# Shared high/low operand tile for the normalised activations, and a two-matmul form of the split-precision GEMM for part of the second FFN layer

A Trainium2 kernel in Tile, reviewed for correctness before it was run.

## The reference

~~~python
import math
import jax, jax.numpy as jnp
from jax import lax
import numpy as np
D_MODEL = 1024
BATCH = 1
SEQ = 256
DEPTH = 2
N_MIXERS = 2
N_HEADS = 8
HEAD_DIM = D_MODEL // N_HEADS
ATTN_WIDTH = N_HEADS * HEAD_DIM
BLOCK = 256
TOPK_BLOCKS = 3
QUERY_CHUNK = 32
CONV_WIDTH = 3
D_FF = int(math.ceil((8 * D_MODEL / 3) / 256) * 256)
N_ATTN_LAYERS = (DEPTH + 1) // 2
N_CONV_LAYERS = DEPTH // 2
EPS = 1e-6
kernel_name = "hybrid_moba_shortconv_adaln"
def rms_norm(x, gain):
    xf = x.astype(jnp.float32)
    y = xf * lax.rsqrt(jnp.mean(xf * xf, axis=-1, keepdims=True) + EPS)
    return (y * gain.astype(jnp.float32)).astype(x.dtype)
def modulate(x, gain, shift, scale):
    return rms_norm(x, gain) * (1 + scale[:, None, :]) + shift[:, None, :]
def moba_attention(h, w_qkv, w_o, q_gain, k_gain):
    B, S, _ = h.shape
    qkv = (h @ w_qkv).reshape(B, S, 3, N_HEADS, HEAD_DIM).transpose(2, 0, 3, 1, 4)
    q = rms_norm(qkv[0], q_gain) * (HEAD_DIM ** -0.5)
    k = rms_norm(qkv[1], k_gain)
    v = qkv[2]
    n_blocks = -(-S // BLOCK)
    pad = n_blocks * BLOCK - S
    kp = jnp.pad(k, ((0, 0), (0, 0), (0, pad), (0, 0)))
    vp = jnp.pad(v, ((0, 0), (0, 0), (0, pad), (0, 0)))
    k_blocks = kp.reshape(B, N_HEADS, n_blocks, BLOCK, HEAD_DIM)
    v_blocks = vp.reshape(B, N_HEADS, n_blocks, BLOCK, HEAD_DIM)
    k_mean = jnp.mean(k_blocks.astype(jnp.float32), axis=3).astype(k.dtype)
    n_sel = min(TOPK_BLOCKS, n_blocks)
    bi = jnp.arange(B)[:, None, None, None]
    hi = jnp.arange(N_HEADS)[None, :, None, None]
    blk_ids = jnp.arange(n_blocks)
    def chunk(ci):
        q0 = ci * QUERY_CHUNK
        nb = q0 // BLOCK
        qc = lax.dynamic_slice_in_dim(q, q0, QUERY_CHUNK, axis=2)
        k_own = lax.dynamic_slice_in_dim(kp, nb * BLOCK, BLOCK, axis=2)
        v_own = lax.dynamic_slice_in_dim(vp, nb * BLOCK, BLOCK, axis=2)
        route = jnp.einsum('bhqd,bhnd->bhqn', qc, k_mean).astype(jnp.float32)
        route = jnp.where(blk_ids < nb, route, -jnp.inf)
        _, idx = lax.top_k(route, n_sel)
        k_sel = k_blocks[bi, hi, idx]
        v_sel = v_blocks[bi, hi, idx]
        qpos = q0 + jnp.arange(QUERY_CHUNK)
        kpos = nb * BLOCK + jnp.arange(BLOCK)
        s_own = jnp.einsum('bhqd,bhkd->bhqk', qc, k_own).astype(jnp.float32)
        s_own = jnp.where(kpos[None, :] <= qpos[:, None], s_own, -jnp.inf)
        s_sel = jnp.einsum('bhqd,bhqjkd->bhqjk', qc, k_sel).astype(jnp.float32)
        slot_ok = jnp.arange(n_sel) < nb
        s_sel = jnp.where(slot_ok[:, None], s_sel, -jnp.inf)
        s_sel = s_sel.reshape(B, N_HEADS, QUERY_CHUNK, n_sel * BLOCK)
        p = jax.nn.softmax(jnp.concatenate([s_own, s_sel], axis=-1), axis=-1).astype(v.dtype)
        p_own = p[..., :BLOCK]
        p_sel = p[..., BLOCK:].reshape(B, N_HEADS, QUERY_CHUNK, n_sel, BLOCK)
        return (jnp.einsum('bhqk,bhkd->bhqd', p_own, v_own)
                + jnp.einsum('bhqjk,bhqjkd->bhqd', p_sel, v_sel))
    o = lax.map(chunk, jnp.arange(S // QUERY_CHUNK))
    o = o.transpose(1, 0, 3, 2, 4).reshape(B, S, ATTN_WIDTH)
    return o @ w_o
def short_conv(h, w_in, conv_w, w_out):
    S = h.shape[1]
    b_gate, c_gate, u = jnp.split(h @ w_in, 3, axis=-1)
    u = c_gate * u
    up = jnp.pad(u, ((0, 0), (CONV_WIDTH - 1, 0), (0, 0)))
    y = sum(conv_w[j] * up[:, j:j + S] for j in range(CONV_WIDTH))
    return (b_gate * y) @ w_out
def swiglu(h, w_gate_up, w_down):
    g, u = jnp.split(h @ w_gate_up, 2, axis=-1)
    return (jax.nn.silu(g) * u) @ w_down
def setup_inputs(seed: int = 0) -> dict:
    key = jax.random.key(seed)
    ks = jax.random.split(key, 16)
    f32 = jnp.float32
    nrm = lambda k, shape, s: (jax.random.normal(k, shape, f32) * s)
    return {
        "x": nrm(ks[0], (BATCH, SEQ, D_MODEL), 1.0),
        "c": nrm(ks[1], (BATCH, D_MODEL), 1.0),
        "w_ada": nrm(ks[2], (DEPTH, D_MODEL, 6 * D_MODEL), 0.5 * D_MODEL ** -0.5),
        "b_ada": nrm(ks[3], (DEPTH, 6 * D_MODEL), 0.02),
        "norm_mix": 1.0 + nrm(ks[4], (DEPTH, D_MODEL), 0.02),
        "norm_ffn": 1.0 + nrm(ks[5], (DEPTH, D_MODEL), 0.02),
        "w_qkv": nrm(ks[6], (N_ATTN_LAYERS, D_MODEL, 3 * ATTN_WIDTH), D_MODEL ** -0.5),
        "w_o": nrm(ks[7], (N_ATTN_LAYERS, ATTN_WIDTH, D_MODEL), ATTN_WIDTH ** -0.5),
        "q_gain": 1.0 + nrm(ks[8], (N_ATTN_LAYERS, HEAD_DIM), 0.02),
        "k_gain": 1.0 + nrm(ks[9], (N_ATTN_LAYERS, HEAD_DIM), 0.02),
        "w_in": nrm(ks[10], (N_CONV_LAYERS, D_MODEL, 3 * D_MODEL), D_MODEL ** -0.5),
        "conv_w": nrm(ks[11], (N_CONV_LAYERS, CONV_WIDTH, D_MODEL), CONV_WIDTH ** -0.5),
        "w_out": nrm(ks[12], (N_CONV_LAYERS, D_MODEL, D_MODEL), D_MODEL ** -0.5),
        "w_gate_up": nrm(ks[13], (DEPTH, D_MODEL, 2 * D_FF), D_MODEL ** -0.5),
        "w_down": nrm(ks[14], (DEPTH, D_FF, D_MODEL), D_FF ** -0.5),
    }
def reference(x, c, w_ada, b_ada, norm_mix, norm_ffn, w_qkv, w_o, q_gain, k_gain,
              w_in, conv_w, w_out, w_gate_up, w_down):
    sc = jax.nn.silu(c)
    for i in range(DEPTH):
        mod = sc @ w_ada[i] + b_ada[i]
        sh_m, sc_m, g_m, sh_f, sc_f, g_f = jnp.split(mod, 6, axis=-1)
        h = modulate(x, norm_mix[i], sh_m, sc_m)
        j = i // N_MIXERS
        if i % N_MIXERS == 0:
            y = moba_attention(h, w_qkv[j], w_o[j], q_gain[j], k_gain[j])
        else:
            y = short_conv(h, w_in[j], conv_w[j], w_out[j])
        x = x + g_m[:, None, :] * y
        h = modulate(x, norm_ffn[i], sh_f, sc_f)
        x = x + g_f[:, None, :] * swiglu(h, w_gate_up[i], w_down[i])
    return x
_drawn_inputs = setup_inputs
def setup_inputs(seed=0):
    import zlib
    import numpy as np
    out = dict(_drawn_inputs(seed))
    spreads = {}
    factors = {'norm_mix': 4.619, 'norm_ffn': 6.491, 'q_gain': 8.0, 'k_gain': 8.0}
    for name, (base, spread) in spreads.items():
        noise = np.random.default_rng([zlib.crc32(name.encode()), seed]).standard_normal(out[name].shape)
        drawn = base * np.exp(spread * noise) if base else spread * noise
        out[name] = __import__('jax').numpy.asarray(drawn.astype(out[name].dtype))
    for name, factor in factors.items():
        out[name] = (out[name] * factor).astype(out[name].dtype)
    return out
~~~

## The kernel before

This version passed the check below.

~~~python
from contextlib import ExitStack
import concourse.bass as bass
import concourse.tile as tile
from concourse import mybir
from concourse._compat import with_exitstack
from concourse.masks import make_identity
F32 = mybir.dt.float32
F32R = mybir.dt.float32r
BF16 = mybir.dt.bfloat16
AF = mybir.ActivationFunctionType
ALU = mybir.AluOpType
AX = mybir.AxisListType
P = 128
S = 256
D = 1024
KD = D // P
H = 8
HD = 128
DEPTH = 2
D_FF = 2816
KF = D_FF // P
CW = 256
EPS = 1e-6
MASKED = -1e30
SH_M, SC_M, G_M, SH_F, SC_F, G_F = range(6)
N_COLS = DEPTH * 48 + 58 + KD
@with_exitstack
def trunk_kernel(ctx: ExitStack, tc: tile.TileContext, out_in, x_t, cols_in, scale_in, shift_in, ada_in, qk_rows, kv_in,
                 o_in, in_in, gu_in, down_in, out_f):
    nc = tc.nc
    const = ctx.enter_context(tc.tile_pool(name="const", bufs=1))
    wpool = ctx.enter_context(tc.tile_pool(name="wpool", bufs=1))
    act = ctx.enter_context(tc.tile_pool(name="act", bufs=1))
    tmp = ctx.enter_context(tc.tile_pool(name="tmp", bufs=2))
    psum = ctx.enter_context(tc.tile_pool(name="psum", bufs=1, space=bass.MemoryType.PSUM))
    def ps_gemm(name):
        return psum.tile([P, 2, CW], F32, tag="gemm", name=name, bufs=4)
    def ps_misc(name):
        return psum.tile([P, 512], F32, tag="misc", name=name, bufs=2)
    def ps_alt2(name):
        return psum.tile([P, 2, CW], F32, tag="alt", name=name, bufs=2)
    def ps_alt(name):
        return psum.tile([P, 512], F32, tag="alt", name=name, bufs=2)
    cols = const.tile([P, N_COLS], F32, name="cols")
    nc.sync.dma_start(cols, cols_in)
    b_cols, v_cols, c_cols = cols[:, :DEPTH * 48], cols[:, DEPTH * 48:N_COLS - KD], cols[:, N_COLS - KD:]
    ident = const.tile([P, P], F32, name="ident")
    make_identity(nc, ident)
    one = const.tile([P, 1], F32, name="one")
    nc.vector.memset(one, 1.0)
    one_b = const.tile([P, 1], BF16, name="one_b")
    nc.vector.memset(one_b, 1.0)
    firsts = const.tile([P, 1], F32, name="firsts")
    nc.vector.memset(firsts, 0.0)
    for g in range(4):
        nc.vector.memset(firsts[32 * g:32 * g + 1], 1.0)
    inv_d = const.tile([P, 1], F32, name="inv_d")
    nc.vector.memset(inv_d, 1.0 / D)
    eps = const.tile([P, 1], F32, name="eps")
    nc.vector.memset(eps, EPS)
    causal = const.tile([P, P], F32, name="causal")
    nc.gpsimd.memset(causal, 0.0)
    nc.gpsimd.affine_select(out=causal, in_=causal, pattern=[[-1, P]], compare_op=ALU.is_ge, fill=MASKED, base=0,
                            channel_multiplier=1)
    mask_r = const.tile([P, P], F32R, name="mask_r")
    ident_r = const.tile([P, P], F32R, name="ident_r")
    sc = const.tile([P, KD], F32, name="sc")
    def load(src, n, name):
        wf = wpool.tile([P, 8, CW], F32, tag="wf", name=name, bufs=5)
        flat = wf.rearrange("p k c -> p (k c)")[:, :n]
        nc.sync.dma_start(flat, src)
        return flat
    def prep(src, nk, name, early=False):
        wf = load(src, nk * CW, "wf_" + name).rearrange("p (k c) -> p k c", c=CW)
        wh = wpool.tile([P, 8, CW], F32R, tag="wh", name="wh_" + name, bufs=3)
        wl = wpool.tile([P, 8, CW], F32R, tag="wl", name="wl_" + name, bufs=3)
        half = nk // 2
        for a, b in ((0, half), (half, nk)):
            with tc.high_priority(400 if early and a == 0 else 0):
                nc.scalar.activation(wh[:, a:b], wf[:, a:b], AF.Copy)
                nc.vector.tensor_sub(wl[:, a:b], wf[:, a:b], wh[:, a:b].bitcast(F32))
        return wh, wl
    mod = const.tile([P, DEPTH * 48], F32, name="mod")
    c_all = const.tile([P, D], F32, name="c_all")
    def ada_sum(dst, w, name):
        t = tmp.tile([P, D], F32, tag="prod", name="prod_" + name, bufs=1)
        nc.vector.scalar_tensor_tensor(t, w, 1.0, c_all, op0=ALU.mult, op1=ALU.mult, accum_out=dst)
    def ada_piece(l, part, i):
        w = load(ada_in[l, part, i], 2 * D, f"wa_{l}_{part}_{i}").rearrange("p (n d) -> p n d", d=D)
        for n in range(2):
            ada_sum(mcol(l, part, 2 * i + n), w[:, n], f"{l}_{part}_{i}_{n}")
        if i == 3:
            m = mod[:, l * 48 + part * KD:][:, :KD]
            nc.vector.tensor_add(m, m, b_cols[:, l * 48 + part * KD:][:, :KD])
            if part in (SC_M, SC_F):
                g = v_cols[:, (0 if part == SC_M else 16) + l * KD:][:, :KD]
                nc.vector.scalar_tensor_tensor(m, m, 1.0, g, op0=ALU.add, op1=ALU.mult)
    def mcol(l, part, k):
        i = l * 48 + part * KD + k
        return mod[:, i:i + 1]
    def ada_first(m):
        return tuple(wpool.tile([P, 8, CW], F32, tag="wf", name=f"wa0_{t}{m}", bufs=5)
                     .rearrange("p k c -> p (k c)").rearrange("p (n d) -> p n d", n=2) for t in ("sh", "sc"))
    def load_first(tiles, src, k):
        nc.sync.dma_start(tiles[:, k % 2], src[k])
    def first_rows(k):
        wf = wpool.tile([P, 8, CW], F32, tag="wf", name=f"wf_qk_{k}", bufs=5)
        flat = wf.rearrange("p k c -> p (k c)")
        n = D if k else D // 2
        for cs in (slice(0, n), slice(n, D + D // 2)):
            nc.sync.dma_start(flat[:, cs], qk_rows[k][:, cs])
        return wf
    def room(tag, n, name, dtype=F32):
        size = {"al": KF * S + 16, "ah": KF * S, "zh": KD * (S + 32), "zl": KD * (S + 2)}.get(tag, KD * S)
        return act.tile([P, size], dtype, tag=tag, name=name)[:, 16 if tag == "al" else 0:][:, :n]
    def pair_rows(flat):
        return flat.rearrange("p (k s) -> p k s", s=S)
    def new_pair(tag, name, nk):
        return tuple(pair_rows(room(tag + p, nk * S, name + p, F32R)) for p in "hl")
    room("al", 1, "first_al")
    xT = act.tile([P, KD, S], F32, name="xT")
    hs = new_pair("h", "m0", KD)
    room("ah", 1, "first_ah")
    x_tok = room("zh", 2 * D, "x_tok").rearrange("p (t d) -> p t d", d=D)
    for t in range(2):
        nc.sync.dma_start(x_tok[:, t], x_t[:, t])
    shifts, scales = ada_first(0)
    load_first(scales, scale_in, 0)
    load_first(shifts, shift_in, 0)
    wf = first_rows(0)
    qg = const.tile([P, 1], F32, name="qg")
    kg = v_cols[:, 57:58]
    def conv_col(j, k):
        return v_cols[:, 32 + j * KD + k:][:, :1]
    chunks = []
    def add(key, src, nk=KD):
        chunks.append(("w", key, src, nk))
    def ada(l, part):
        return [("a", l, part, i) for i in range(4)]
    def mix(adas, ws, skip=0):
        done = 0
        for i, w in enumerate(ws):
            chunks.append(w)
            want = (len(adas) * max(i + 1 - skip, 0)) // (len(ws) - skip)
            chunks.extend(adas[done:want])
            done = want
    def w(key, src, nk=KD):
        return ("w", key, src, nk)
    qkv = []
    for n, t in ((1, "k"), (2, "v")):
        for j in range(2 if t == "k" else 0, 4):
            qkv.append(w((t, j), kv_in[n * 4 + j - 6]))
    qkv += [w(("o", j), o_in[j]) for j in range(4)]
    adas = ada(0, G_M) + ada(0, SC_F) + ada(0, SH_F)
    for i, ch in enumerate(qkv):
        chunks.append(ch)
        chunks.extend(a for a, at in zip(adas, (2, 2, 2, 2, 4, 4, 4, 4, 7, 7, 8, 8)) if at == i)
    def ffn_chunks(l):
        gu, dn = [], []
        for j in range(KF // 2):
            gu.append(w(("g", l, j), gu_in[l, j]))
            gu.append(w(("u", l, j), gu_in[l, KF // 2 + j]))
        for j in range(4):
            for i, (a, n) in enumerate(((0, 8), (8, 8), (16, 6))):
                dn.append(w(("d", l, j, i), down_in[l, j][:, a * CW:(a + n) * CW], n))
        return gu, dn
    gu, dn = ffn_chunks(0)
    mix(ada(0, G_F) + ada(1, SH_M) + ada(1, SC_M), gu, 4)
    mix(ada(1, G_M) + ada(1, SC_F), dn)
    cin = []
    for j in range(4):
        for n, t in ((1, "cg"), (2, "cu"), (0, "cb")):
            cin.append(w((t, j), in_in[n * 4 + j]))
    late = dict(zip((6, 8, 10, 12), ada(1, SH_F)))
    for i, ch in enumerate(cin + [w(("co", j), out_in[j]) for j in range(4)]):
        chunks.append(ch)
        if i in late:
            chunks.append(late[i])
    gu, dn = ffn_chunks(1)
    mix(ada(1, G_F), gu, 4)
    mix([], dn)
    ready = {}
    pos = [0]
    order = [i for i, ch in enumerate(chunks) if ch[0] == "w"]
    place = {chunks[i][1]: n for n, i in enumerate(order)}
    AHEAD = 2
    first_two = [(t, l, 0) for t in "gu" for l in range(2)] + [("cg", 0), ("cu", 0)]
    def produce(upto):
        while pos[0] < len(chunks) and pos[0] <= upto:
            ch = chunks[pos[0]]
            if ch[0] == "a":
                ada_piece(*ch[1:])
            else:
                ready[ch[1]] = prep(ch[2], ch[3], "_".join(map(str, ch[1])), ch[1] in first_two)
            pos[0] += 1
    def get(key):
        n = place[key]
        produce(order[min(n + AHEAD, len(order) - 1)])
        return ready.pop(key)
    def mm3(ps, lhs, rhs, first, last, cut=0):
        (ah, al), (bh, bl) = lhs, rhs
        nc.tensor.matmul(ps, ah, bh, start=first, stop=False, skip_group_check=True)
        nc.tensor.matmul(ps, ah, bl, start=False, stop=False, skip_group_check=True)
        for a, b in ((0, cut), (cut, S)) if cut else ((0, None),):
            nc.tensor.matmul(ps[:, a:b], al, bh[:, a:b], start=False, stop=last, skip_group_check=True)
    def feat_gemm(parts, xs, nk, cuts=()):
        cuts = list(cuts)
        xh, xl = xs
        for k in range(nk):
            for ps, (wh, wl) in parts:
                for o in range(2):
                    cs = slice(o * P, (o + 1) * P)
                    mm3(ps[:, o], (wh[:, k, cs], wl[:, k, cs]), (xh[:, k], xl[:, k]),
                        k == 0 and o == 0, k == nk - 1, cuts.pop(0) if o and k % 2 and cuts else 0)
    def tok_gemm(parts, xs, nk, between={}):
        xh, xl = xs
        for k in range(nk):
            for fn, *args in between.get(k, ()):
                fn(*args)
            for ps, (wh, wl) in parts:
                for t in range(2):
                    ts = slice(t * P, (t + 1) * P)
                    mm3(ps[:, t], (xh[:, k, ts], xl[:, k, ts]), (wh[:, k], wl[:, k]),
                        k == 0 and t == 0, k == nk - 1)
    RAW = KD * (S + 2)
    def wide_pair(name):
        flat = [room("z" + p, RAW, name + p, F32R) for p in "hl"]
        return (tuple(f[:, :KD * S].rearrange("p (k s) -> p k s", s=S) for f in flat),
                tuple(f.rearrange("p (k s) -> p k s", s=S + 2) for f in flat))
    def raw_in(pair):
        flat = [t.rearrange("p k s -> p (k s)") for t in pair]
        return tuple(f[:, KF * S - RAW:].rearrange("p (k s) -> p k s", s=S + 2) for f in flat)
    def rstd_rows(r, name):
        ps = ps_misc(name)
        for t in range(2):
            nc.tensor.transpose(ps[:, t * P:(t + 1) * P], r[:, t:t + 1].to_broadcast([P, P]), ident)
        return ps[:, :S]
    def modulated_tile(hs, l, sh, scl, rows, k, name):
        t = tmp.tile([P, S], F32, tag="t", name="t_" + name, bufs=3)
        nc.vector.scalar_tensor_tensor(t, xT[:, k], mcol(l, scl, k), rows, op0=ALU.mult, op1=ALU.mult)
        nc.scalar.activation(hs[0][:, k], t, AF.Identity, bias=mcol(l, sh, k))
        nc.vector.scalar_tensor_tensor(hs[1][:, k], t, mcol(l, sh, k), hs[0][:, k].bitcast(F32),
                                       op0=ALU.add, op1=ALU.subtract)
    def modulated(l, sh, scl, rows, name):
        hs = new_pair("h", name, KD)
        for k in range(KD):
            modulated_tile(hs, l, sh, scl, rows, k, f"{name}_{k}")
        return hs
    class Norm:
        def __init__(self, name, l, sh, scl, raw):
            self.name, self.n, self.l, self.sh, self.scl, self.raw = name, 0, l, sh, scl, raw
        def square(self, k):
            sq = tmp.tile([P, S], F32, tag="sq", name=f"sq_{self.name}_{k}", bufs=2)
            nc.scalar.activation(sq, xT[:, k], AF.Square)
            if self.n == 0:
                self.sum = sq
            elif self.n == 1:
                s = tmp.tile([P, S], F32, tag="ssum", name=f"ss_{self.name}_{k}", bufs=1)
                nc.vector.tensor_add(s, self.sum, sq)
                self.sum = s
            else:
                nc.vector.tensor_add(self.sum, self.sum, sq)
            self.n += 1
        def operand(self, k):
            rh, rl = self.raw
            a = mcol(self.l, self.scl, k)
            nc.scalar.activation(rh[:, k, :S], xT[:, k], AF.Copy, scale=a)
            nc.vector.scalar_tensor_tensor(rl[:, k, :S], xT[:, k], a, rh[:, k, :S].bitcast(F32), op0=ALU.mult,
                                           op1=ALU.subtract)
            if k == (4 if self.sh == SH_F else 0):
                i = self.l * 48 + self.sh * KD
                sh = mod[:, i:i + KD].unsqueeze(2).to_broadcast([P, KD, 2])
                nc.scalar.activation(rh[:, :, S:], sh, AF.Copy)
                nc.vector.tensor_sub(rl[:, :, S:], sh, rh[:, :, S:].bitcast(F32))
        def rstd(self):
            ps = ps_misc("ms_" + self.name)
            for t in range(2):
                ts = slice(t * P, (t + 1) * P)
                nc.tensor.matmul(ps[:, t:t + 1], self.sum[:, ts], inv_d, start=True, stop=True)
            sd = tmp.tile([P, 2], F32, tag="sd", name="sd_" + self.name)
            r = tmp.tile([P, 2], F32, tag="rs", name="rs_" + self.name)
            with tc.high_priority(400):
                nc.scalar.activation(sd, ps[:, :2], AF.Sqrt, bias=eps)
                nc.vector.reciprocal(r, sd)
            self.r = r
        def rows(self):
            rows = tmp.tile([P, S], F32, tag="rrow", name="rrow_" + self.name, bufs=1)
            rr = rstd_rows(self.r, "rr_" + self.name)
            with tc.high_priority(400):
                nc.scalar.activation(rows, rr, AF.Copy)
            return rows
    def residual(ps, l, gate, k):
        nc.vector.scalar_tensor_tensor(xT[:, k], ps, mcol(l, gate, k), xT[:, k], op0=ALU.mult, op1=ALU.add)
    def out_proj(keys, xs, l, gate, done, between={}):
        groups = [[0, 1], [2], [3]] if len(keys[0]) == 1 else [[j] for j in range(4)]
        for js in groups:
            pss = {(j, o): psum.tile([P, S], F32, tag="gemm", name=f"op_{keys[j][0][0][0]}_{l}_{j}_{o}", bufs=4)
                   for j in js for o in range(2)}
            base = 0
            total = sum(nk for _, nk in keys[0])
            for i, (_, nk) in enumerate(keys[0]):
                ws = {j: get(keys[j][i][0]) for j in js}
                tiles = [(j, o, k) for j in js for o in range(2) for k in range(nk)]
                if js[0] == 0:
                    tiles.sort(key=lambda t: t[2])
                last = None
                for j, o, k in tiles:
                    if js[0] == 0 and k != last:
                        last = k
                        for fn, *args in between.get(k, ()):
                            fn(*args)
                    wh, wl = ws[j]
                    cs = slice(o * P, (o + 1) * P)
                    mm3(pss[j, o], (wh[:, k, cs], wl[:, k, cs]), (xs[0][:, base + k], xs[1][:, base + k]),
                        base + k == 0, base + k == total - 1)
                base += nk
            with tc.high_priority(400):
                ks = [[2 * j + o] for j, o in pss]
                ks = [sum(ks, [])] if js[0] == 3 else ks
                pss = {2 * j + o: ps for (j, o), ps in pss.items()}
                for group in ks:
                    for k in group:
                        residual(pss[k], l, gate, k)
                    for fn in done:
                        for k in group:
                            fn(k)
    def split(dst, k, src, name, psum_src=False):
        nc.scalar.activation(dst[0][:, k], src, AF.Copy)
        nc.vector.tensor_sub(dst[1][:, k], src, dst[0][:, k].bitcast(F32))
    def settle(name):
        ps = ps_misc("settle_" + name)
        for i in range(2):
            nc.tensor.matmul(ps[:, i:i + 1], one_b.to_broadcast([P, P]), one_b, start=True, stop=True, skip_group_check=True)
    def raw_gemm(keys, norm, name):
        raw = norm.raw
        pss = [[psum.tile([P, S + 2], F32, tag=tag, name=f"raw_{name}_{i}{o}", bufs=n) for o in range(2)]
               for i, (tag, n) in enumerate((("gemm", 4), ("alt", 2)))]
        ws = [get(k) for k in keys]
        for k in range(KD):
            if k == 3:
                norm.rstd()
            if k == 4:
                rows = norm.rows()
                with tc.high_priority(400):
                    hs = modulated(norm.l, norm.sh, norm.scl, rows, name)
            for ps, (wh, wl) in zip(pss, ws):
                for o in range(2):
                    cs = slice(o * P, (o + 1) * P)
                    mm3(ps[o], (wh[:, k, cs], wl[:, k, cs]), (raw[0][:, k], raw[1][:, k]), k == 0, k == KD - 1)
        settle(name)
        res = []
        for i, tag in enumerate("sa"):
            y = tmp.tile([P, 2, S], F32, tag=tag, name=f"rawy_{name}_{i}")
            b = tmp.tile([P, 2], F32, tag="rawb", name=f"rawb_{name}_{i}")
            for o in range(2):
                nc.vector.tensor_copy(b[:, o:o + 1], pss[i][o][:, S:S + 1])
                nc.vector.tensor_mul(y[:, o], pss[i][o][:, :S], rows)
            res.append((y, b))
        return res[0], res[1], hs
    def ffn(l, norm, av, done):
        for j in range(KF // 2):
            if j == 0:
                (s, bs), (a, ba), hs = raw_gemm([("g", l, j), ("u", l, j)], norm, f"f{l}")
                for o in range(2):
                    nc.scalar.activation(s[:, o], s[:, o], AF.Silu, bias=bs[:, o:o + 1])
                    nc.vector.scalar_tensor_tensor(a[:, o], a[:, o], ba[:, o:o + 1], s[:, o], op0=ALU.add,
                                                   op1=ALU.mult)
            else:
                pg, pu = ps_gemm(f"pg_{l}_{j}"), ps_gemm(f"pu_{l}_{j}")
                feat_gemm([(pg, get(("g", l, j)))], hs, KD, (128, 64, 192, 96) if (l, j) == (0, 1) else ())
                feat_gemm([(pu, get(("u", l, j)))], hs, KD)
                s = tmp.tile([P, 2, S], F32, tag="s", name=f"s_{l}_{j}")
                nc.scalar.activation(s, pg, AF.Silu)
                a = tmp.tile([P, 2, S], F32, tag="a", name=f"a_{l}_{j}")
                nc.vector.tensor_mul(a, s, pu)
            split(av, slice(2 * j, 2 * j + 2), a, f"{l}_{j}")
        out_proj([[(("d", l, j, i), n) for i, n in enumerate((8, 8, 6))] for j in range(4)], av, l, G_F, done)
    def mod_sums(w, name):
        n = w.shape[1]
        ps = ps_misc("mod_ps_" + name)[:, :n * P]
        for k in range(KD):
            g = 32 * (k % 4)
            nc.tensor.matmul(ps[g:g + 32].rearrange("p (n c) -> p n c", c=P), sc[:, k:k + 1].to_broadcast([P, 32]),
                             w[:, :, k * P:(k + 1) * P], start=k < 4, stop=k >= 4, skip_group_check=True,
                             tile_position=(0, g))
        y = tmp.tile([P, 2 * P], F32, tag="t", name="mod_y_" + name, bufs=3)[:, :n * P]
        nc.scalar.activation(y, ps, AF.Copy)
        return y
    def mod_columns(y, name):
        ps = ps_misc(f"mod_c_{name}")
        n = y.shape[1] // P
        for i in range(n):
            nc.tensor.matmul(ps[:, i:i + 1], y[:, i * P:(i + 1) * P], firsts, start=True, stop=True)
        return ps[:, :n]
    def shift_columns(y, k):
        ps = mod_columns(y, f"sh{k}")
        for n in range(ps.shape[1]):
            nc.scalar.activation(mcol(0, SH_M, k + n), ps[:, n:n + 1], AF.Identity,
                                 bias=b_cols[:, SH_M * KD + k + n:][:, :1])
    def scale_of(m, k, sums):
        nc.vector.scalar_tensor_tensor(m, sums, b_one[:, k:k + 1], v_cols[:, k:k + 1], op0=ALU.add, op1=ALU.mult)
    def scale_column(w, k):
        m = mcol(0, SC_M, k)
        ada_sum(m, w, f"sc{k}")
        scale_of(m, k, m)
    def normed(k):
        t = tmp.tile([P, S], F32, tag="t", name=f"t_m0_{k}", bufs=3)
        nc.vector.scalar_tensor_tensor(t, xT[:, k], mcol(0, SC_M, k), rows0, op0=ALU.mult, op1=ALU.mult)
        return t
    def h_operand(k, t):
        nc.scalar.activation(hs[0][:, k], t, AF.Identity, bias=mcol(0, SH_M, k))
        nc.vector.scalar_tensor_tensor(hs[1][:, k], t, mcol(0, SH_M, k), hs[0][:, k].bitcast(F32),
                                       op0=ALU.add, op1=ALU.subtract)
    def w_part(wf, ops, a, b):
        wh, wl = ops
        nc.scalar.activation(wh[:, a:b], wf[:, a:b], AF.Copy)
        nc.vector.tensor_sub(wl[:, a:b], wf[:, a:b], wh[:, a:b].bitcast(F32))
    def w_operands(k, wf):
        ops = (wpool.tile([P, 8, CW], F32R, tag="wh", name=f"wh_qk_{k}", bufs=3),
               wpool.tile([P, 8, CW], F32R, tag="wl", name=f"wl_qk_{k}", bufs=3))
        w_part(wf, ops, 0, 2)
        return ops
    def operands(k, t, wf, ops):
        h_operand(k, t)
        w_part(wf, ops, 2, 4)
        w_part(wf, ops, 4, 6)
    def first_products(k, ops, js):
        wh, wl = ops
        for j in js:
            for t in range(2):
                ts = slice(t * P, (t + 1) * P)
                if j < 4:
                    lhs, rhs = (wh[:, j, ts], wl[:, j, ts]), (hs[0][:, k], hs[1][:, k])
                else:
                    lhs, rhs = (hs[0][:, k, ts], hs[1][:, k, ts]), (wh[:, j], wl[:, j])
                mm3(accs[j][:, t], lhs, rhs, k == 0 and t == 0, k == KD - 1)
    accs = [ps_gemm(f"pq_{j}") for j in range(4)] + [ps_alt2(f"pk_{j}") for j in range(2)]
    def keep_warm(n):
        ps = ps_misc("warm")
        for _ in range(n):
            nc.tensor.matmul(ps[:, :2 * P].rearrange("p (n c) -> p n c", c=P), ident_r,
                             ident_r.unsqueeze(1).to_broadcast([P, 2, P]), start=True, stop=True, skip_group_check=True)
    def turn_x(i, room):
        ps = room(f"xT_{i}").rearrange("p (k s) -> p k s", s=S)
        for k in range(2):
            for t in range(2):
                nc.tensor.transpose(ps[:, k, t * P:(t + 1) * P], x_tok[:, t, (2 * i + k) * P:][:, :P], ident)
        return ps
    with tc.manual_schedule(engines={mybir.EngineType.PE, mybir.EngineType.DVE, mybir.EngineType.Activation}):
        nc.vector.tensor_copy(ident_r, ident)
        nc.vector.tensor_copy(mask_r, causal)
        std = const.tile([P, 2], F32, name="std0")
        nc.scalar.activation(std[:, :1], eps, AF.Silu)
        keep_warm(4)
        nc.scalar.activation(sc, c_cols, AF.Silu)
        nc.scalar.activation(std[:, :1], eps, AF.Sqrt)
        b_one = const.tile([P, KD], F32, name="b_one")
        nc.vector.tensor_scalar(b_one, b_cols[:, SC_M * KD:][:, :KD], 1.0, None, op0=ALU.add)
        nc.vector.tensor_scalar(qg, v_cols[:, 56:57], HD ** -0.5, None, op0=ALU.mult)
        c_ps = [ps_alt(f"c_ps_{i}") for i in range(2)]
        for k in range(KD):
            nc.tensor.matmul(c_ps[k // 4][:, k % 4 * P:][:, :P], sc[:, k:k + 1].to_broadcast([P, P]), ident, start=True,
                             stop=True)
        keep_warm(6)
        sq = room("zl", RAW, "sq0")
        ssq = const.tile([P, 2], F32, name="ssq0")
        nc.scalar.activation(sq[:, :D], x_tok[:, 0], AF.Square, accum_out=ssq[:, 0:1])
        nc.vector.scalar_tensor_tensor(sq[:, D:2 * D], x_tok[:, 1], 1.0, x_tok[:, 1], op0=ALU.mult, op1=ALU.mult,
                                       accum_out=ssq[:, 1:2])
        for i in range(2):
            nc.scalar.activation(c_all[:, i * 512:(i + 1) * 512], c_ps[i], AF.Copy)
        nc.scalar.activation(std, ssq, AF.Sqrt, bias=eps, scale=1.0 / D)
        rstd0 = const.tile([P, 2], F32, name="rstd0")
        nc.vector.reciprocal(rstd0, std)
        x_ps = turn_x(0, ps_alt)
        nc.vector.tensor_copy(xT[:, 0:2], x_ps)
        y = mod_sums(scales[:, 0:1], "sc0")
        rr0 = rstd_rows(rstd0, "rr_0")
        rows0 = tmp.tile([P, S], F32, tag="rrow", name="rows0", bufs=1)
        nc.scalar.activation(rows0, rr0, AF.Copy)
        ps = mod_columns(y, "sc0")
        scale_of(mcol(0, SC_M, 0), 0, ps)
        y = mod_sums(shifts[:, 0:1], "sh0")
        x_ps = turn_x(1, ps_alt)
        t = normed(0)
        nc.vector.tensor_copy(xT[:, 2:4], x_ps)
        ops = w_operands(0, wf)
        shift_columns(y, 0)
        x_ps = [turn_x(i, ps_alt) for i in (2, 3)]
        operands(0, t, wf, ops)
        for i in range(2):
            nc.scalar.activation(xT[:, 4 + 2 * i:6 + 2 * i], x_ps[i], AF.Copy)
        for k in range(KD):
            n = k + 1
            if n < KD:
                if n % 2 == 0:
                    shifts, scales = ada_first(n // 2)
                    load_first(shifts, shift_in, n)
                    load_first(shifts, shift_in, n + 1)
                elif n == 1:
                    load_first(shifts, shift_in, 1)
                load_first(scales, scale_in, n)
                wf = first_rows(n)
            ja, jb = ((2, 3), (1, 2), (1, 4), (0, 3))[min(k, 3)]
            sums = n < KD and (n == 1 or n % 2 == 0)
            first_products(k, ops, range(0, ja))
            if sums:
                y = mod_sums(shifts[:, 1:2] if n == 1 else shifts, f"sh{n}")
            if n < KD:
                scale_column(scales[:, n % 2], n)
            first_products(k, ops, range(ja, jb))
            if n < KD:
                ops_n = w_operands(n, wf)
                if sums:
                    shift_columns(y, n)
                t = normed(n)
            first_products(k, ops, range(jb, 6))
            if n < KD:
                operands(n, t, wf, ops_n)
                ops = ops_n
    qT = room("ah", 2 * H * S, "qkT").rearrange("p (a h s) -> p a h s", a=2, h=H)
    vp = room("al", 2 * D + H * 3 * P, "vp")
    v_sb = vp[:, :2 * D].rearrange("p (t d) -> p t d", d=D)
    probs = vp[:, 2 * D:].rearrange("p (h s) -> p h s", s=3 * P)
    rq = const.tile([P, 2, 2, 4], F32, name="rq")
    def tok_rstd(dst, src, name):
        ss = tmp.tile([P, 4], F32, tag="ss", name="ss_" + name)
        for t in range(2):
            for h in range(2):
                sq = tmp.tile([P, HD], F32, tag="sqh", name=f"sqh_{name}_{t}{h}")
                nc.scalar.activation(sq, src[:, t, h * HD:(h + 1) * HD], AF.Square,
                                     accum_out=ss[:, 2 * t + h:2 * t + h + 1])
        sd = tmp.tile([P, 4], F32, tag="sd4", name="sd_" + name)
        nc.scalar.activation(sd, ss, AF.Sqrt, bias=eps, scale=1.0 / HD)
        nc.vector.reciprocal(dst, sd)
    turned, prob = {}, {}
    q_sq = {}
    def q_features(j, src):
        q_sq[j] = tmp.tile([P, 2, CW], F32, tag="s", name=f"qsq_{j}")
        nc.scalar.activation(q_sq[j], src, AF.Square)
        nc.vector.tensor_scalar(qT[:, 0, 2 * j:2 * j + 2], src, qg, None, op0=ALU.mult)
    def q_sums(ps, a):
        for g in range(4):
            nc.tensor.matmul(ps[32 * g:32 * g + 32, a], one.to_broadcast([P, 32]), q_sq[2 * a + g // 2][:, g % 2],
                             start=True, stop=True, skip_group_check=True, tile_position=(0, 32 * g))
    def q_rstd(src):
        y = tmp.tile([P, 2, S], F32, tag="s", name="q_y")
        nc.scalar.activation(y, src, AF.Copy)
        ps = ps_misc("q_cols")
        for a in range(2):
            for t in range(2):
                nc.tensor.transpose(ps[:, (2 * a + t) * P:][:, :P], y[:, a, t * P:(t + 1) * P], ident)
        sd = tmp.tile([P, 2, 2, 4], F32, tag="sdq", name="sd_q", bufs=1)
        nc.scalar.activation(sd, ps.rearrange("p (a t g r) -> p a t g r", a=2, t=2, r=32)[:, :, :, :, 0], AF.Sqrt,
                             bias=eps, scale=1.0 / HD)
        nc.vector.reciprocal(rq, sd)
    def to_features(j, src):
        tk = tmp.tile([P, 2, CW], F32, tag="s", name=f"tk_{j}")
        rk = tmp.tile([P, 4], F32, tag="rk", name=f"rk_{j}")
        tok_rstd(rk, src, f"{j}")
        for t in range(2):
            for h in range(2):
                cs = slice(h * HD, (h + 1) * HD)
                nc.scalar.activation(tk[:, t, cs], src[:, t, cs], AF.Copy, scale=rk[:, 2 * t + h:2 * t + h + 1])
        turned[j] = tk
    def turn(j):
        tk = turned.pop(j)
        pt = ps_misc(f"pt_{j}")
        for h in range(2):
            for t in range(2):
                nc.tensor.transpose(pt[:, h * S + t * P:][:, :P], tk[:, t, h * HD:(h + 1) * HD], ident)
        nc.scalar.activation(qT[:, 1, 2 * j:2 * j + 2], pt.rearrange("p (h s) -> p h s", s=S), AF.Copy, scale=kg)
    def softmax(h):
        q, k = qT[:, 0, h], qT[:, 1, h]
        ps = ps_alt(f"s_{h}")
        nc.tensor.matmul(ps[:, 0:P], q[:, 0:P], k[:, 0:P], start=True, stop=False, skip_group_check=True)
        nc.tensor.matmul(ps[:, P:3 * P], q[:, P:S], k, start=False, stop=False, skip_group_check=True)
        nc.tensor.matmul(ps.rearrange("p (t q) -> p t q", t=2)[:, :, :P], ident_r,
                         mask_r.unsqueeze(1).to_broadcast([P, 2, P]), start=False, stop=True, skip_group_check=True)
        mx = tmp.tile([P, 2], F32, tag="mx", name=f"mx_{h}")
        nb = tmp.tile([P, 2], F32, tag="nb", name=f"nb_{h}")
        sums = tmp.tile([P, 2], F32, tag="sums", name=f"sums_{h}")
        rs = tmp.tile([P, 2], F32, tag="rsm", name=f"rsm_{h}")
        pr = tmp.tile([P, 3 * P], F32, tag="a", name=f"pr_{h}")
        spans = (slice(0, P), slice(P, 3 * P))
        for t, sp in enumerate(spans):
            nc.vector.reduce_max(mx[:, t:t + 1], ps[:, sp], axis=AX.X)
        r = rq[:, h // 4, :, h % 4]
        nc.vector.scalar_tensor_tensor(nb, mx, -1.0, r, op0=ALU.mult, op1=ALU.mult)
        for t, sp in enumerate(spans):
            nc.scalar.activation(pr[:, sp], ps[:, sp], AF.Exp, bias=nb[:, t:t + 1], scale=r[:, t:t + 1],
                                 accum_out=sums[:, t:t + 1])
        nc.vector.reciprocal(rs, sums)
        for t, sp in enumerate(spans):
            nc.scalar.activation(pr[:, sp], pr[:, sp], AF.Copy, scale=rs[:, t:t + 1])
        prob[h] = pr
    def turn_probs(h):
        pr = prob.pop(h)
        pt = ps_misc(f"prt_{h}")
        for i in range(3):
            nc.tensor.transpose(pt[:, i * P:(i + 1) * P], pr[:, i * P:(i + 1) * P], ident)
        nc.scalar.activation(probs[:, h], pt[:, :3 * P], AF.Copy)
    ov, _ = wide_pair("ov")
    def mix_values(h):
        po = ps_misc(f"po_{h}")
        cs = slice(h * HD, (h + 1) * HD)
        nc.tensor.matmul(po[:, :S], v_sb[:, 0, cs], probs[:, h, :S], start=True, stop=False)
        nc.tensor.matmul(po[:, P:S], v_sb[:, 1, cs], probs[:, h, S:], start=False, stop=True)
        split(ov, h, po[:, :S], f"o{h}")
    ahead = get(("k", 2))
    for j in range(3):
        q_features(j, accs[j])
    q_ps = ps_misc("q_sums").rearrange("p (a s) -> p a s", s=S)
    q_sums(q_ps, 0)
    q_features(3, accs[3])
    q_sums(q_ps, 1)
    q_rstd(q_ps)
    for j in range(2):
        to_features(j, accs[4 + j])
    plan = {}
    points = [[2, 2], [2, 6], [3, 2], [3, 6], [4, 2], [4, 6], [5, 2], [5, 5], [6, 0], [6, 3], [6, 5]]
    plan[0, 4] = [(turn, 0)]
    for i, at in enumerate(points):
        plan[tuple(at)] = [(fn, n) for fn, n, ok in ((mix_values, i - 3, 0 <= i - 3), (turn_probs, i - 2, 0 <= i - 2 < 8),
                                                     (turn, i + 1, i < 3), (softmax, i, i < 8)) if ok]
    def between(g):
        return {k: plan[g, k] for k in range(KD) if (g, k) in plan}
    for j in range(2, 4):
        pk = ps_gemm(f"pk_{j}")
        tok_gemm([(pk, ahead if j == 2 else get(("k", j)))], hs, KD, between(j - 2))
        to_features(j, pk)
    for j in range(4):
        pv = ps_gemm(f"pv_{j}")
        tok_gemm([(pv, get(("v", j)))], hs, KD, between(2 + j))
        nc.scalar.activation(v_sb[:, :, j * CW:(j + 1) * CW], pv, AF.Copy)
    av = new_pair("a", "a0", KF)
    n0 = Norm("n0", 0, SH_F, SC_F, raw_in(av))
    out_proj([[(("o", j), KD)] for j in range(4)], ov, 0, G_M, (n0.square, n0.operand), between(6))
    zv, zraw = wide_pair("zv")
    n1 = Norm("n1", 1, SH_M, SC_M, zraw)
    ffn(0, n0, av, (n1.square, n1.operand))
    ups = [act.tile([P, 2, S + 2], F32, tag=f"up{i}", name=f"up{i}") for i in range(2)]
    for u in ups:
        nc.vector.memset(u[:, :, 0:2], 0.0)
    for j in range(4):
        up = ups[j % 2]
        if j == 0:
            (cg, bc), (cu, bu), hs = raw_gemm([("cg", j), ("cu", j)], n1, "m1")
            for o in range(2):
                nc.scalar.activation(cg[:, o], cg[:, o], AF.Identity, bias=bc[:, o:o + 1])
                nc.vector.scalar_tensor_tensor(up[:, o, 2:], cu[:, o], bu[:, o:o + 1], cg[:, o], op0=ALU.add,
                                               op1=ALU.mult)
        else:
            pc, pu = ps_gemm(f"pc_{j}"), ps_gemm(f"pu_{j}")
            feat_gemm([(pc, get(("cg", j)))], hs, KD)
            feat_gemm([(pu, get(("cu", j)))], hs, KD)
            cg = tmp.tile([P, 2, S], F32, tag="s", name=f"cg_{j}")
            nc.scalar.activation(cg, pc, AF.Copy)
            with tc.high_priority(400):
                nc.vector.tensor_mul(up[:, :, 2:], cg, pu)
        pb = (ps_alt2 if j else ps_gemm)(f"pb_{j}")
        feat_gemm([(pb, get(("cb", j)))], hs, KD, () if j else (128, 64, 192, 96))
        y = tmp.tile([P, 2, S], F32, tag="a", name=f"y_{j}")
        with tc.high_priority(400):
            for o in range(2):
                k = 2 * j + o
                nc.scalar.activation(y[:, o], up[:, o, 0:S], AF.Copy, scale=conv_col(0, k))
            for i in (1, 2):
                for o in range(2):
                    nc.vector.scalar_tensor_tensor(y[:, o], up[:, o, i:i + S], conv_col(i, 2 * j + o), y[:, o],
                                                   op0=ALU.mult, op1=ALU.add)
        z = tmp.tile([P, 2, S], F32, tag="s", name=f"z_{j}")
        with tc.high_priority(400):
            nc.vector.tensor_mul(z, y, pb)
            split(zv, slice(2 * j, 2 * j + 2), z, f"z{j}")
    av = new_pair("a", "a1", KF)
    n2 = Norm("n2", 1, SH_F, SC_F, raw_in(av))
    out_proj([[(("co", j), KD)] for j in range(4)], zv, 1, G_M, (n2.square, n2.operand))
    def store(k):
        if k >= KD - 2:
            nc.sync.dma_start(out_f[:, k], xT[:, k])
        elif k % 2:
            nc.sync.dma_start(out_f[:, k - 1:k + 1], xT[:, k - 1:k + 1])
    ffn(1, n2, av, (store,))
def _lay_out(inputs):
    import numpy as np
    a = {k: np.asarray(v) for k, v in inputs.items()}
    def feats(v):
        return v.reshape(-1, P).T
    def chunks(w):
        k, j = w.shape[0] // P, w.shape[1] // CW
        return w.reshape(k, P, j, CW).transpose(2, 1, 0, 3).reshape(j, P, k * CW)
    ada = a["w_ada"].reshape(DEPTH, D, 6, KD, P)
    turned = ada.transpose(0, 2, 3, 4, 1)
    qkv = a["w_qkv"][0]
    def sums(part):
        return ada[0, :, part].reshape(KD, P, KD, P).transpose(2, 1, 0, 3).reshape(KD, P, D)
    return {
        "out": chunks(a["w_out"][0]),
        "x_tok": a["x"][0].reshape(2, P, D).transpose(1, 0, 2),
        "cols": np.concatenate([feats(a[n]) for n in ("b_ada", "norm_mix", "norm_ffn", "conv_w", "q_gain", "k_gain", "c")],
                               axis=1),
        "scale": np.concatenate([sums(SC_M)[:1], turned[0, SC_M, 1:]]),
        "shift": sums(SH_M),
        "ada": turned.reshape(DEPTH, 6, 4, 2, P, D).transpose(0, 1, 2, 4, 3, 5).reshape(DEPTH, 6, 4, P, 2 * D),
        "qk_rows": qkv[:, :D + D // 2].reshape(KD, P, D + D // 2),
        "kv": chunks(qkv[:, D + D // 2:]),
        "o": chunks(a["w_o"][0]),
        "in": chunks(a["w_in"][0]),
        "gate_up": np.stack([chunks(w) for w in a["w_gate_up"]]),
        "down": np.stack([chunks(w) for w in a["w_down"]]),
    }
def kernel(**inputs):
    import numpy as _np
    import concourse.bacc as _bacc
    import concourse.tile as _tile
    from concourse import mybir as _mybir
    from concourse.bass_utils import run_bass_kernel_spmd as _run
    nc = _bacc.Bacc("TRN2", target_bir_lowering=False, num_devices=1)
    arrays, args = {}, []
    for name, a in _lay_out(inputs).items():
        a = _np.ascontiguousarray(a)
        arrays[f"in_{name}_dram"] = a
        args.append(nc.dram_tensor(f"in_{name}_dram", a.shape, _mybir.dt.from_np(a.dtype), kind="ExternalInput").ap())
    args.append(nc.dram_tensor("out_0_dram", (P, KD, S), _mybir.dt.from_np(_np.dtype("float32")),
                               kind="ExternalOutput").ap())
    with _tile.TileContext(nc) as tc:
        trunk_kernel(tc, *args)
    r = _run(nc, [arrays], core_ids=[0])
    return _np.ascontiguousarray(r.results[0]["out_0_dram"].transpose(2, 1, 0).reshape(1, S, D))
~~~

## The change

The high and low F32R halves of the modulated activations move into one tile, `hp`, with the two halves of each k-slab adjacent. A new `feat_gemm2` can then stream both halves past one load of the high weights in a single 512-column matmul. The output is broadcast so that both halves add into the same 256 PSUM columns, which makes two matmuls out of three. It is used for the `u` GEMMs with odd `j` in layer 1.

~~~diff
--- before.py
+++ after.py
@@ -118,9 +118,10 @@
     def new_pair(tag, name, nk):
         return tuple(pair_rows(room(tag + p, nk * S, name + p, F32R)) for p in "hl")
     room("al", 1, "first_al")
     xT = act.tile([P, KD, S], F32, name="xT")
-    hs = new_pair("h", "m0", KD)
+    hp = act.tile([P, KD, 2, S], F32R, name="hp")
+    hs = hp[:, :, 0], hp[:, :, 1]
     room("ah", 1, "first_ah")
     x_tok = room("zh", 2 * D, "x_tok").rearrange("p (t d) -> p t d", d=D)
     for t in range(2):
         nc.sync.dma_start(x_tok[:, t], x_t[:, t])
@@ -211,8 +212,17 @@
                 for o in range(2):
                     cs = slice(o * P, (o + 1) * P)
                     mm3(ps[:, o], (wh[:, k, cs], wl[:, k, cs]), (xh[:, k], xl[:, k]),
                         k == 0 and o == 0, k == nk - 1, cuts.pop(0) if o and k % 2 and cuts else 0)
+    def feat_gemm2(parts, nk):
+        for k in range(nk):
+            for ps, (wh, wl) in parts:
+                for o in range(2):
+                    cs = slice(o * P, (o + 1) * P)
+                    nc.tensor.matmul(ps[:, o], wl[:, k, cs], hp[:, k, 0], start=k == 0 and o == 0, stop=False,
+                                     skip_group_check=True)
+                    nc.tensor.matmul(ps[:, o].unsqueeze(1).to_broadcast([P, 2, S]), wh[:, k, cs], hp[:, k],
+                                     start=False, stop=k == nk - 1, skip_group_check=True)
     def tok_gemm(parts, xs, nk, between={}):
         xh, xl = xs
         for k in range(nk):
             for fn, *args in between.get(k, ()):
@@ -241,9 +251,8 @@
         nc.scalar.activation(hs[0][:, k], t, AF.Identity, bias=mcol(l, sh, k))
         nc.vector.scalar_tensor_tensor(hs[1][:, k], t, mcol(l, sh, k), hs[0][:, k].bitcast(F32),
                                        op0=ALU.add, op1=ALU.subtract)
     def modulated(l, sh, scl, rows, name):
-        hs = new_pair("h", name, KD)
         for k in range(KD):
             modulated_tile(hs, l, sh, scl, rows, k, f"{name}_{k}")
         return hs
     class Norm:
@@ -367,9 +376,12 @@
                                                    op1=ALU.mult)
             else:
                 pg, pu = ps_gemm(f"pg_{l}_{j}"), ps_gemm(f"pu_{l}_{j}")
                 feat_gemm([(pg, get(("g", l, j)))], hs, KD, (128, 64, 192, 96) if (l, j) == (0, 1) else ())
-                feat_gemm([(pu, get(("u", l, j)))], hs, KD)
+                if l == 1 and j % 2:
+                    feat_gemm2([(pu, get(("u", l, j)))], KD)
+                else:
+                    feat_gemm([(pu, get(("u", l, j)))], hs, KD)
                 s = tmp.tile([P, 2, S], F32, tag="s", name=f"s_{l}_{j}")
                 nc.scalar.activation(s, pg, AF.Silu)
                 a = tmp.tile([P, 2, S], F32, tag="a", name=f"a_{l}_{j}")
                 nc.vector.tensor_mul(a, s, pu)
~~~

## The check

The check is the build for the chip, then a run in the instruction-level simulator with its race detector on. The run must end, and the outputs must be finite and agree with the reference within bounds. The ways it can end:

A. it passes
B. a data race: two accesses to the same memory (SBUF, PSUM or DRAM) that nothing orders, a PSUM bank conflict among them
C. a semaphore race: a wait that different increments can meet, or an increment or clear that is not ordered with a wait and can change what the wait sees
D. deadlock or hang: instructions wait on each other for ever, whether the build finds the cycle, the simulator stops, or the run times out
E. NaN or inf turns up in an output or on the way
F. wrong values: finite, but they differ from the reference by more than the check allows
G. a read of memory that was never written or still holds another tile's data, or an access out of bounds
H. the build refuses the kernel: no space, an operand or instruction that the hardware rules do not allow, or a check of the builder such as low-precision accumulation
I. the chip stops the program with an error

## The review, before the run

**Least trusted: the doubled output in `feat_gemm2`.** The second matmul writes `ps[:, o].unsqueeze(1).to_broadcast([P, 2, S])`. This access pattern has 512 elements but only 256 distinct addresses, each named twice with step 0. The moving operand `hp[:, k]` is [P, 2, 256]: the high half, then the low half. The result is right only if column 256+c adds onto the value that column c of the same instruction has just stored.

The Trainium skill's PSUM page describes accumulation element by element against the written bit, which would make the sum work if elements are handled in sequence. It does not describe one matmul naming an address twice, and nothing else in this kernel does so. Every earlier zero-step view is an input, such as `mask_r.unsqueeze(1).to_broadcast` and `ident_r.unsqueeze(1).to_broadcast`.

An executor that gathers old values, adds the whole product and scatters it back keeps only the last write. Each step would then contribute `wl·hh + wh·hl` and lose `wh·hh`, the dominant term. The affected tiles would be `u` for j = 1, 3, 5, 7, 9 of layer 1, ten of its 22 feature slabs. `u` would fall to rounding-residual size there, so those slabs would add almost nothing to the down projection. The output would stay finite and miss any reasonable bound.

**Flags.** At k=0, o=0 the `wl` matmul has `start=True` and clears the bank's bits. At o=1 the bits of columns 256..511 are clear, so its `wl` matmul overwrites. In both cases the `wl` matmul sets the bits before the doubled matmul with `start=False`. This ordering is right, and stale PSUM is not read.

**Legality.** 512 moving columns is the stated limit. For o=1 the real extent is bytes 1024..2047, inside one 2 KiB bank. A builder that sized the output by element count would see a bank crossing, and one that bans repeated output addresses would refuse it. Neither check is in evidence. Shapes agree and both operands are F32R.

**`hp` lifetime.** The `hh` and `hl` tags gave each activation set a new allocation, while one tile now serves m0, f0, m1 and f1. Each rewrite in `modulated_tile` is traced after the last reader of the previous set:
- the v GEMMs precede f0;
- the j=10 `g`/`u` GEMMs precede m1;
- the `cb` j=3 GEMM precedes f1.

Tile tracks WAR and RAW on these slices. `high_priority(400)` changes order only among ready work, so there is no race and no new slot cycle.

**Scope.** `modulated` no longer binds `hs`, so it resolves to the outer tuple. The later `hs = raw_gemm(...)` rebinds that name to the same views. `feat_gemm2` reads `hp`, which holds f1 by j=1 because `raw_gemm` ran at j=0.

**Space.** Two 8 KiB tiles per partition become one of 16 KiB, at the same place in the allocation order. No pool grows.

**Layout.** `hp[:, :, 0]` is [P, KD, S] with a k step of 512. `hs[0][:, k]` and `xh[:, k, ts]` stay unit-step, so `tok_gemm`, `first_products` and `feat_gemm` see the same values. `hp[:, k]` is 512 contiguous floats.

**Uninitialised reads.** Both halves of all eight slabs are written before any GEMM reads them.

**PSUM conflicts and semaphores.** `pu` keeps its `gemm` slot. `tensor_mul(a, s, pu)` follows all matmuls through the tracked tile. Nothing is hand-synchronised.

**Numerics.** If both halves accumulate, the three products are the same and only the order of addition changes.

All suspicions but the first are closed by code. The repeated output address is not, and no line shows that both contributions survive.

A 0.37, B 0.02, C 0.01, D 0.01, E 0.01, F 0.46, G 0.02, H 0.09, I 0.01.

Forecast: F

## The result

The version was refused by the build.

~~~text
AssertionError: Matmult output 0 (pu_1_1_5297): the access pattern [[512, 128], [0, 2], [1, 256]] ([step, count] pairs, steps in elements) names some elements more than once. No semaphore wait can go between two writes of one instruction, and bass does not define which of them stays (an accumulating DMA loses additions). Name each element once, or split the instruction into several, each waiting for the one before to complete.
  line 740, in kernel: trunk_kernel(tc, *args)
  line 696, in trunk_kernel: ffn(1, n2, av, (store,))
  line 381, in ffn: feat_gemm2([(pu, get(("u", l, j)))], KD)
  line 223, in feat_gemm2: nc.tensor.matmul(ps[:, o].unsqueeze(1).to_broadcast([P, 2, S]), wh[:, k, cs], hp[:, k],
~~~

## The repair

A later version passed the same check. Against the failing version:

~~~diff
--- before.py
+++ after.py
@@ -213,15 +213,19 @@
                     cs = slice(o * P, (o + 1) * P)
                     mm3(ps[:, o], (wh[:, k, cs], wl[:, k, cs]), (xh[:, k], xl[:, k]),
                         k == 0 and o == 0, k == nk - 1, cuts.pop(0) if o and k % 2 and cuts else 0)
-    def feat_gemm2(parts, nk):
+    def feat_gemm2(pss, w, nk, low_first):
+        wh, wl = w
         for k in range(nk):
-            for ps, (wh, wl) in parts:
-                for o in range(2):
-                    cs = slice(o * P, (o + 1) * P)
-                    nc.tensor.matmul(ps[:, o], wl[:, k, cs], hp[:, k, 0], start=k == 0 and o == 0, stop=False,
-                                     skip_group_check=True)
-                    nc.tensor.matmul(ps[:, o].unsqueeze(1).to_broadcast([P, 2, S]), wh[:, k, cs], hp[:, k],
-                                     start=False, stop=k == nk - 1, skip_group_check=True)
+            for o in range(2):
+                cs = slice(o * P, (o + 1) * P)
+                ps = pss[o].rearrange("p (a s) -> p a s", s=S)
+                for low in (low_first, not low_first):
+                    if low:
+                        nc.tensor.matmul(ps[:, 0], wl[:, k, cs], hp[:, k, 0], start=k == 0 and low_first,
+                                         stop=k == nk - 1 and not low_first, skip_group_check=True)
+                    else:
+                        nc.tensor.matmul(ps, wh[:, k, cs], hp[:, k], start=k == 0 and not low_first,
+                                         stop=k == nk - 1 and low_first, skip_group_check=True)
     def tok_gemm(parts, xs, nk, between={}):
         xh, xl = xs
         for k in range(nk):
@@ -375,16 +379,25 @@
                     nc.vector.scalar_tensor_tensor(a[:, o], a[:, o], ba[:, o:o + 1], s[:, o], op0=ALU.add,
                                                    op1=ALU.mult)
             else:
-                pg, pu = ps_gemm(f"pg_{l}_{j}"), ps_gemm(f"pu_{l}_{j}")
+                split_up = l == 1 and j % 2
+                pg, pu = ps_gemm(f"pg_{l}_{j}"), None if split_up else ps_gemm(f"pu_{l}_{j}")
                 feat_gemm([(pg, get(("g", l, j)))], hs, KD, (128, 64, 192, 96) if (l, j) == (0, 1) else ())
-                if l == 1 and j % 2:
-                    feat_gemm2([(pu, get(("u", l, j)))], KD)
+                if split_up:
+                    pus = [ps_alt(f"pu_{l}_{j}_{o}") for o in range(2)]
+                    feat_gemm2(pus, get(("u", l, j)), KD, j % 4 == 1)
                 else:
                     feat_gemm([(pu, get(("u", l, j)))], hs, KD)
                 s = tmp.tile([P, 2, S], F32, tag="s", name=f"s_{l}_{j}")
                 nc.scalar.activation(s, pg, AF.Silu)
                 a = tmp.tile([P, 2, S], F32, tag="a", name=f"a_{l}_{j}")
-                nc.vector.tensor_mul(a, s, pu)
+                if split_up:
+                    for o in range(2):
+                        b = tmp.tile([P, S], F32, tag="t", name=f"pub_{l}_{j}_{o}", bufs=3)
+                        nc.scalar.activation(b, pus[o][:, S:], AF.Copy)
+                        nc.vector.tensor_add(b, b, pus[o][:, :S])
+                        nc.vector.tensor_mul(a[:, o], s[:, o], b)
+                else:
+                    nc.vector.tensor_mul(a, s, pu)
             split(av, slice(2 * j, 2 * j + 2), a, f"{l}_{j}")
         out_proj([[(("d", l, j, i), n) for i, n in enumerate((8, 8, 6))] for j in range(4)], av, l, G_F, done)
     def mod_sums(w, name):
~~~

## Why

**The fault.** It is in the output of the second matmul in `feat_gemm2`:

`nc.tensor.matmul(ps[:, o].unsqueeze(1).to_broadcast([P, 2, S]), wh[:, k, cs], hp[:, k],`

`pu` comes from `ps_gemm` with shape `[P, 2, CW]` in F32, so a partition row is 2 × 256 = 512 elements. `ps[:, o]` takes 256 of them. `unsqueeze(1).to_broadcast([P, 2, S])` then adds a dimension of count 2 and step 0. The result is the printed pattern `[[512, 128], [0, 2], [1, 256]]`: 512 output elements per partition over 256 addresses, each named twice.

The two halves of `hp[:, k]` were meant to add into the same columns within one instruction. The builder rejects this matmul output because it "names some elements more than once": no semaphore wait can go between the two writes, and the message says that which of them stays is not defined.

**Where it stops.** The branch is `if l == 1 and j % 2:`, so its first use is layer 1, j = 1. That agrees with the tile name `pu_1_1_5297` and the call `ffn(1, n2, av, (store,))`. Every trip of k and o issues the same shape of output, so the first one is refused: k = 0, o = 0, after the ordinary `wl` matmul. Nothing was simulated, and the refusal says nothing about values.

**What the repair does.** It gives each `o` a whole PSUM tile of 512 floats: `pus = [ps_alt(f"pu_{l}_{j}_{o}") for o in range(2)]`. The output becomes `pss[o].rearrange("p (a s) -> p a s", s=S)`, so `wh` times the high half lands in columns 0..255 and `wh` times the low half in 256..511. Every address is named once. The `wl` product goes to `ps[:, 0]`.

The two halves are then added after the matmuls. ScalarE copies `pus[o][:, S:]` to SBUF, `nc.vector.tensor_add(b, b, pus[o][:, :S])` adds the other half, and the product with `s` follows. This cures the fault: the sum that the repeated address was to form is now explicit, and two matmuls per step remain.

**Lines that follow from it.**
- The start condition loses `o == 0`, since each `o` now has its own bank and must clear its own bits.
- The copy to SBUF keeps `tensor_add` to a single PSUM input. The Trainium skill's PSUM page says VectorE reads a second one as zeros.
- `None if split_up` drops the unused `gemm` tile.

**Lines that have nothing to do with it.** `hp`, the views `hs` and the removed `new_pair` in `modulated` stay as they were, and the later version passed with them. The alternation `j % 4 == 1` for `low_first` swaps the order of the two matmuls and moves the start and stop flags to match. With low first, the `wl` matmul clears the bank, and the following `wh` matmul adds in the first half and overwrites in the second. With high first, the `wh` matmul starts the whole bank. Either order serves here; the refusal does not call for the swap, and its purpose is not shown.

**Not settled.** No run shows what the doubled output would have computed, in the simulator or on a chip.

## On a chip

Nothing shown settles this for a matmul: the PSUM page describes adding element by element where the written bit is set, but says nothing of one instruction naming an address twice. The tool message says that bass does not define which write stays. If the chip lost an addition, `u` would silently come out wrong in those slabs; that is an inference, not run.

## The review in hindsight

The review found the right line and the right property: "512 elements but only 256 distinct addresses, each named twice with step 0". It also saw that every other zero-step view in the kernel is an input. It then chose F, with H at 0.09.

The step that went wrong is under Legality: a builder "that bans repeated output addresses would refuse it. Neither check is in evidence." Lack of evidence for a check was taken as a build that very likely lets the pattern through, and the weight went to how an executor might treat the second write. That question was never reached.

The builder's check, which was not shown before the run, needs the pattern alone: a step of 0 with count 2 on an output is visible when the instruction is made, before values exist. The Trainium skill's DMA page already gives the rule for DMA destinations, to name each element once, with a step of 0 and a count above 1 as an example. It does not cover matmuls, but it was reason to rank a refusal much higher.

The findings on `hp`, its lifetime and the scope of `hs` agree with the later version, which kept those lines and passed.

## What to carry to other kernels

When a change puts a broadcast, a step of 0 or overlapping rows into an operand, first ask whether the operand is read or written. The zero-step inputs of this kernel built; a zero-step matmul output was refused while the instruction was being made. To fold two products into one matmul, give each its own columns and add them afterwards, reading at most one tensor input from PSUM per VectorE instruction.
